# A change to a kernel

A Trainium2 kernel in Tile for eight cores. Each change is traced through the code before it is run; then its result is given, and at the end why.

## The inputs

From the reference program:

~~~python
D_MODEL = 1024
BATCH = 1
SEQ = 256
DEPTH = 1
CHUNK = 64
N_META = 16
POOL_WIDTH = 512
POOL_WINDOWS = (2, 4, 8, 16)
POOL_GROUPS = len(POOL_WINDOWS)
POOL_GROUP_DIM = POOL_WIDTH // POOL_GROUPS
POOL_OUT_DIM = D_MODEL // POOL_GROUPS
CONV_WIDTH = 512
CONV_KERNEL = 31
N_BRANCHES = 2
IN_COLS = POOL_WIDTH + 2 * CONV_WIDTH + N_BRANCHES * D_MODEL
N_EXPERTS = 32
TOP_K = 4
D_EXPERT = D_MODEL
SWIGLU_LIMIT = 7.0
SWIGLU_ALPHA = 1.702
MOE_BLOCK = 256
RMS_EPS = 1e-5
LN_EPS = 1e-5
kernel_name = "hybrid_pool_conformerconv_moe_block"
_drawn_inputs = setup_float32
def setup_float32(seed: int = 0) -> dict:
    key = jax.random.key(0)
    ks = jax.random.split(key, 24)
    f32 = jnp.float32
    n = lambda k, s, sc: jax.random.normal(k, s, f32) * sc
    L_ = DEPTH
    return {
        "x": n(ks[0], (BATCH, SEQ, D_MODEL), 1.0),
        "meta_tokens": n(ks[1], (N_META, D_MODEL), 1.0),
        "norm_mix_g": 1.0 + n(ks[2], (L_, D_MODEL), 0.05),
        "w_in": n(ks[3], (L_, D_MODEL, IN_COLS), D_MODEL ** -0.5),
        "b_in": n(ks[4], (L_, IN_COLS), 0.02),
        "w_pool_grp": n(ks[5], (L_, POOL_GROUPS, POOL_GROUP_DIM, POOL_OUT_DIM), POOL_GROUP_DIM ** -0.5),
        "pool_scale": 1.0 + n(ks[6], (L_, D_MODEL), 0.1),
        "w_dwconv": n(ks[7], (L_, CONV_KERNEL, CONV_WIDTH), CONV_KERNEL ** -0.5),
        "b_dwconv": n(ks[8], (L_, CONV_WIDTH), 0.02),
        "conv_ln_g": 1.0 + n(ks[9], (L_, CONV_WIDTH), 0.05),
        "conv_ln_b": n(ks[10], (L_, CONV_WIDTH), 0.02),
        "w_pw2": n(ks[11], (L_, CONV_WIDTH, D_MODEL), CONV_WIDTH ** -0.5),
        "b_pw2": n(ks[12], (L_, D_MODEL), 0.02),
        "w_out": n(ks[13], (L_, D_MODEL, D_MODEL), D_MODEL ** -0.5),
        "norm_ffn_g": 1.0 + n(ks[14], (L_, D_MODEL), 0.05),
        "router_w": n(ks[15], (L_, D_MODEL, N_EXPERTS), D_MODEL ** -0.5),
        "router_b": n(ks[16], (L_, N_EXPERTS), 0.01),
        "w_gate_up": n(ks[17], (L_, N_EXPERTS, D_MODEL, 2 * D_EXPERT), D_MODEL ** -0.5),
        "b_gate_up": n(ks[18], (L_, N_EXPERTS, 2 * D_EXPERT), 0.02),
        "w_down": n(ks[19], (L_, N_EXPERTS, D_EXPERT, D_MODEL), D_EXPERT ** -0.5),
        "b_down": n(ks[20], (L_, N_EXPERTS, D_MODEL), 0.02),
        "norm_final_g": 1.0 + n(ks[21], (D_MODEL,), 0.05),
    }
def setup_float32(seed=0):
    import zlib
    import numpy as np
    out = dict(_drawn_inputs(seed))
    spreads = {}
    factors = {'b_gate_up': 5.768, 'b_down': 6.568}
    for name, (base, spread) in spreads.items():
        noise = np.random.default_rng([zlib.crc32(name.encode()), seed]).standard_normal(out[name].shape)
        drawn = base * np.exp(spread * noise) if base else spread * noise
        out[name] = __import__('jax').numpy.asarray(drawn.astype(out[name].dtype))
    for name, factor in factors.items():
        out[name] = (out[name] * factor).astype(out[name].dtype)
    return out
def setup_inputs():
    return {k: jnp.asarray(v).astype(jnp.bfloat16) for k, v in setup_float32(0).items()}
~~~

## The kernel

This version passes the check below. Parts that the changes do not touch are left out, as marked.

~~~python
import concourse.bass as bass
from concourse import mybir
from concourse.libnrt import PhysicalAddress, get_dma_mask_from_physical, logical_to_physical_core_id
BF = mybir.dt.bfloat16
F32 = mybir.dt.float32
HF = mybir.dt.float16
ALU = mybir.AluOpType
ACT = mybir.ActivationFunctionType
AX = mybir.AxisListType
C8 = ("core_a", "core_b", "hbm")
RG = [list(range(8))]
D = 1024
NM = 16
L = 272
NE = 4
CAP = 64
EPS = 1e-5
def input_shard_spec():
    return {
        "w_pool_grp": (None, ("core_a", "core_b"), None, "hbm"),
        "pool_scale": (None, C8),
        "w_dwconv": (None, None, C8),
# ... lines 23 to 31 left out
def kernel(tc, ins, outs):
    nc = tc.nc
    out = outs[0]
    def sync_dep(later, earlier, why):
        tc.add_manual_dep(
            later.ins, earlier.ins.name,
            mybir.DependencyInfo(mybir.DependencyClass.Sync, mybir.DependencyReason.DATA),
            reason=why)
    def after(later, earlier):
        tc.add_manual_dep(
            later.ins, earlier.ins.name,
            mybir.DependencyInfo(mybir.DependencyClass.NoSync, mybir.DependencyReason.DATA),
            reason="issue order")
    def later(engine, first):
        class Later:
            def __getattr__(self, name):
                def call(*args, **kw):
                    i_ = getattr(engine, name)(*args, **kw)
                    after(i_, first)
                    return i_
                return call
        return Later()
    import contextlib
    with contextlib.ExitStack() as st:
        cst = st.enter_context(tc.tile_pool(name="cst", bufs=1))
        wp = st.enter_context(tc.tile_pool(name="wp", bufs=2))
        wpc = st.enter_context(tc.tile_pool(name="wpc", bufs=1))
        est = contextlib.ExitStack()
        sb = est.enter_context(tc.tile_pool(name="sb", bufs=1))
        c_all = cst.tile([128, 8, 128], HF, name="c_all")
        mixed_r = sb.tile([128, 256], HF, name="mixed_r")
        recv1 = cst.tile([128, 1024], HF, name="recv1")
        gates = sb.tile([128, 3, 256], HF, name="gates")
        pool_r = sb.tile([64, 256], HF, name="pool_r")
        hn_all = cst.tile([128, 8, 256], HF, name="hn_all")
        g_all = cst.tile([128, 2, 32], F32, name="g_all")
        recv2 = cst.tile([128, 2048], HF, name="recv2")
        o_all = cst.tile([128, 8, 131], F32, name="o_all")
        ones = cst.tile([128, 128], BF, name="ones")
        nc.vector.memset(ones[:], 1.0)
        ident = cst.tile([128, 128], BF, name="ident")
        nc.gpsimd.affine_select(ident[:], ones[:], pattern=[[-1, 128]], base=0, channel_multiplier=1,
                                compare_op=ALU.is_equal, fill=0.0)
        identh = cst.tile([128, 128], HF, name="identh")
        nc.vector.tensor_copy(identh[:], ident[:])
        tri = cst.tile([128, 128], BF, name="tri")
        nc.gpsimd.affine_select(tri[:], ones[:], pattern=[[1, 128]], base=0, channel_multiplier=-1,
                                compare_op=ALU.is_gt, fill=0.0)
        iota1 = cst.tile([128, CAP], F32, name="iota1")
        nc.gpsimd.iota(iota1[:], pattern=[[1, CAP]], base=1, channel_multiplier=0,
                       allow_small_or_imprecise_dtypes=True)
        nhalf = cst.tile([128, 4], F32, name="nhalf")
        nc.vector.memset(nhalf[:], -0.5)
        eps1 = cst.tile([128, 1], F32, name="eps1")
        nc.vector.memset(eps1[:], EPS)
        warm = cst.tile([128, 4], F32, name="warm")
        nc.scalar.activation(warm[:], nhalf[:], ACT.Sigmoid)
        wgu = ins["w_gate_up"]
        wdn = ins["w_down"]
        gu_t, dn_t = [], []
        AHEAD = 12
        sent = []
        def paced(n, **kw):
            i_ = nc.sync.dma_start(**kw)
            at = sent[-1][1] if sent else 0
            done = [j for j, end in sent if end <= at - AHEAD]
            if done:
                sync_dep(i_, done[-1], "pace")
            sent.append((i_, at + n))
        def load_gu(e, pool, ks=range(8)):
            if len(gu_t) == e:
                gu_t.append([])
            for k in ks:
                if k % 2 == 0:
                    t_ = pool.tile([128, 2, 2048], BF, name=f"gu{k}", tag=f"gu{k}")
                    gu_t[e] += [t_[:, 0], t_[:, 1]]
                for h in (slice(0, 1024), slice(1024, 2048)) if e or k else (slice(0, 2048),):
                    paced(4 if e or k else 8, out=gu_t[e][k][:, h], in_=wgu[0, e, k * 128:(k + 1) * 128, h])
        def load_dn(e, pool, pairs=False):
            d_l = []
            for k in range(4):
                if pairs:
                    if k % 2 == 0:
                        t2 = pool.tile([128, 2, 2, 1024], BF, name=f"dnp{k // 2}", tag=f"dnp{k // 2}")
                    t_ = t2[:, k % 2]
                else:
                    t_ = pool.tile([128, 2048], BF, name=f"dn{k}", tag=f"dn{k}")
                    t_ = t_[:].rearrange("p (a n) -> p a n", a=2 if e < NE - 1 else 8)
                d_l.append(t_)
                if e < NE - 1:
                    for a in range(2):
                        paced(4, out=t_[:, a], in_=wdn[0, e, (2 * k + a) * 128:(2 * k + a + 1) * 128, :])
                else:
                    src = wdn[0, e, :, k * 256:(k + 1) * 256].rearrange("(a p) n -> p a n", p=128)
                    for a, b in ((0, 4), (4, 7), (7, 8)) if k == 3 else ((0, 4), (4, 8)):
                        paced(b - a, out=t_[:, a:b], in_=src[:, a:b])
            dn_t.append(d_l)
        xt = [sb.tile([128, D], BF, name=f"x{i}") for i in range(2)]
        xm = sb.tile([NM, D], BF, name="xm", tag="xm")
        w_in = sb.tile([128, 8, 448], BF, name="w_in")
        wi = ins["w_in"][0].rearrange("(k p) n -> p k n", p=128)
        rows = sb.tile([64, 128], BF, name="rows")
        b5 = sb.tile([1, 448], BF, name="b5")
        nc.sync.dma_start(out=xt[0][:], in_=ins["x"][0, 0:128, :])
        nc.sync.dma_start(out=xt[1][:], in_=ins["x"][0, 128:256, :])
        nc.sync.dma_start(out=xm[:], in_=ins["meta_tokens"][:, :])
        load_gu(0, wp, [0])
        pid = nc.sync.partition_id()
        gate0 = (pid // 2) * 256 + (pid % 2) * 1024 + 1536
        nc.sync.dma_start(out=w_in[:, :, 64:128], in_=wi[:, :, bass.ds(512 + pid * 64, 64)])
        nc.sync.dma_start(out=w_in[:, :, 128:192], in_=wi[:, :, bass.ds(1024 + pid * 64, 64)])
        nc.sync.dma_start(out=w_in[:, :, 0:64], in_=wi[:, :, bass.ds(pid * 64, 64)])
        nc.sync.dma_start(out=w_in[:, :, 192:448], in_=wi[:, :, bass.ds(gate0, 256)])
        nc.vector.memset(rows[:], 0.0)
        nc.scalar.dma_start(out=rows[0:8, :], in_=ins["norm_mix_g"][0].rearrange("(r c) -> r c", c=128))
        nc.gpsimd.dma_start(out=rows[32:47, :], in_=ins["w_dwconv"][0, 0:30, :].rearrange("(r two) c -> r (two c)", two=2))
        nc.gpsimd.dma_start(out=rows[47:48, 0:64], in_=ins["w_dwconv"][0, 30:31, :])
        bi = ins["b_in"]
        nc.sync.dma_start(out=b5[:, 0:192].rearrange("o (a c) -> o a c", a=3),
                          in_=bi[:, 0:1536].rearrange("o (a c) -> o a c", a=3)[:, :, bass.ds(pid * 64, 64)])
        nc.sync.dma_start(out=b5[:, 192:448], in_=bi[:, bass.ds(gate0, 256)])
        nc.gpsimd.dma_start(out=rows[16:17, :], in_=ins["pool_scale"][:, :])
        nc.gpsimd.dma_start(out=rows[17:18, :], in_=ins["b_pw2"][:, :])
        nc.gpsimd.dma_start(out=rows[8:16, :], in_=ins["norm_ffn_g"][0].rearrange("(r c) -> r c", c=128))
        bdw = sb.tile([1, 64], BF, name="bdw")
        nc.gpsimd.dma_start(out=bdw[:], in_=ins["b_dwconv"][:, :])
        w_pool = sb.tile([64, 2, 128], BF, name="w_pool")
        nc.gpsimd.dma_start(out=w_pool[:], in_=ins["w_pool_grp"][0, 0].rearrange("(h p) n -> p h n", h=2))
        load_gu(0, wp, range(1, 8))
        load_dn(0, wp)
# ... lines 162 to 164 left out
        ident2 = sb.tile([128, 64], BF, name="ident2")
        nc.vector.tensor_tensor(ident2[:], ident[:, 0:64], ident[:, 64:128], op=ALU.add)
        vpid = nc.vector.partition_id()
        with tc.collective(replica_groups=RG, shared_outs=[c_all[:], gates[:], pool_r[:], mixed_r[:], recv1[:], hn_all[:], g_all[:], recv2[:], o_all[:]],
                           sems=15) as cc:
            s_c, s_r1, s_hn, s_g, s_f0, s_f2, s_f3, s_o0, s_o2, s_o3, s_ga, s_po, s_mx, s_f4, s_o4 = cc.sems
            with tc.psum_pool(name="psA", bufs=8) as pp:
                def bank(dt=F32):
                    n = 512 if dt == F32 else 1024
                    return pp.tile([128, n], dt, name="bank", tag="bank")
                pr_ps = bank(BF)
                nc.tensor.transpose(pr_ps[:, 0:64], rows[:], ident[0:64, 0:64])
                cols = cst.tile([128, 64], F32, name="cols")
                nc.vector.tensor_copy(cols[:], pr_ps[:, 0:64])
                g_mix = lambda k: cols[:, k:k + 1]
                g_ffn = lambda k: cols[:, 8 + k:9 + k]
                onel = sb.tile([1, L], BF, name="onel")
                nc.vector.memset(onel[:], 1.0)
                ss = sb.tile([128, 3], F32, name="ss")
                nc.vector.memset(ss[:], 1.0)
                junk = sb.tile([128, D], BF, name="junk", tag="tA0")
                junk2 = sb.tile([128, D], BF, name="junk2", tag="tA1")
                nc.scalar.activation(junk[:], xt[0][:], ACT.Square, accum_out=ss[:, 0:1])
                nc.vector.scalar_tensor_tensor(out=junk2[:], in0=xt[1][:], scalar=1.0, in1=xt[1][:], op0=ALU.mult,
                                               op1=ALU.mult, accum_out=ss[:, 1:2])
                junk3 = sb.tile([NM, D], BF, name="junk3", tag="tC")
                nc.scalar.activation(junk3[:], xm[:], ACT.Square, accum_out=ss[0:NM, 2:3])
                rs = sb.tile([128, 3], F32, name="rs")
                nc.vector.tensor_scalar(rs[:], ss[:], 1.0 / D, EPS, op0=ALU.mult, op1=ALU.add)
                pow_i = nc.gpsimd.tensor_tensor(rs[:], rs[:], nhalf[:, 0:3], op=ALU.pow)
                wdiag = sb.tile([128, 16, 64], BF, name="wdiag")
                wd_i = nc.gpsimd.tensor_tensor(
                    wdiag[:], ident2[:].unsqueeze(1).to_broadcast([128, 16, 64]),
                    cols[:, 32:48].unsqueeze(2).to_broadcast([128, 16, 64]), op=ALU.mult)
                after(wd_i, pow_i)
                def pool_dma(**kw):
                    after(nc.gpsimd.dma_start(**kw), wd_i)
                w_pw2 = sb.tile([128, 4, 128], BF, name="w_pw2")
                pool_dma(out=w_pw2[:], in_=ins["w_pw2"][0].rearrange("(p k) n -> p k n", k=4))
                lnr = sb.tile([1, 1024], BF, name="lnr")
                gfr = sb.tile([1, 1024], BF, name="gfr", tag="xm")
                pool_dma(out=lnr[:, 0:512], in_=ins["conv_ln_g"][:, :])
                pool_dma(out=lnr[:, 512:1024], in_=ins["conv_ln_b"][:, :])
                pool_dma(out=gfr[:], in_=ins["norm_ffn_g"][:, :])
                w_out = sb.tile([128, 2, 512], BF, name="w_out")
                pool_dma(out=w_out[:], in_=ins["w_out"][0].rearrange("(h p) n -> p h n", h=2))
                rw = sb.tile([128, 8, 32], BF, name="rw")
                pool_dma(out=rw[:], in_=ins["router_w"][0].rearrange("(p k) n -> p k n", k=8))
                rb = sb.tile([1, 32], BF, name="rb")
                pool_dma(out=rb[:], in_=ins["router_b"][:, :])
                bgu = cst.tile([9, NE, 2, 128], BF, name="bgu")
                for gi in range(2):
                    nc.vector.memset(bgu[:, :, gi, :], float(gi))
                pool_dma(out=bgu[0:8], in_=ins["b_gate_up"][0].rearrange("e (g m p) -> m e g p", g=2, p=128))
                e8 = cst.tile([9, 8, 64], BF, name="e8")
                nc.vector.memset(e8[:], 1.0)
                xs = [sb.tile([128, D], HF, name=f"xs{i}", tag=f"tA{i}") for i in range(2)]
                xsm = sb.tile([NM, D], HF, name="xsm", tag="tC")
                nc.vector.tensor_scalar(xs[0][:], xt[0][:], rs[:, 0:1], None, op0=ALU.mult)
                nc.vector.tensor_scalar(xsm[:], xm[:], rs[0:NM, 2:3], None, op0=ALU.mult)
                xs_i = nc.vector.tensor_scalar(xs[1][:], xt[1][:], rs[:, 1:2], None, op0=ALU.mult)
                vector = later(nc.vector, xs_i)
                xT = sb.tile([128, 8, L], HF, name="xT", tag="tD")
                for k in range(8):
                    tp = bank(HF)
                    ks = slice(k * 128, (k + 1) * 128)
                    nc.tensor.transpose(tp[:, 0:NM], xsm[:, ks], identh[0:NM, 0:NM])
                    nc.tensor.transpose(tp[:, NM:NM + 128], xs[0][:, ks], identh[:])
                    nc.tensor.transpose(tp[:, NM + 128:L], xs[1][:, ks], identh[:])
                    if k % 2:
                        nc.scalar.activation(xT[:, k, :], tp[:, 0:L], ACT.Copy, scale=g_mix(k))
                    else:
                        nc.vector.tensor_scalar(xT[:, k, :], tp[:, 0:L], g_mix(k), None, op0=ALU.mult)
                def proj(c0, t0, n=128):
                    ps = bank()
                    nc.tensor.matmul(ps[0:n, 0:L - t0], b5[:, c0:c0 + n], onel[:, t0:L], start=True, stop=False)
                    for k in range(8):
                        nc.tensor.matmul(ps[0:n, 0:L - t0], w_in[:, k, c0:c0 + n], xT[:, k, t0:L],
                                         start=False, stop=k == 7)
                    return ps
                ps_vg = proj(64, 0)
                a2 = sb.tile([128, 288], HF, name="a2")
                nc.vector.memset(a2[:], 0.0)
                sg = sb.tile([128, L], F32, name="sg", tag="sg")
# ... lines 249 to 251 left out
                ptab = cst.tile([128, 8, 4], F32, name="ptab")
# ... lines 253 to 255 left out
                pcoef = cst.tile([128, 4], F32, name="pcoef")
                vpar = vpid % 2
                w_pool2 = sb.tile([64, 2, 128], BF, name="w_pool2")
# ... lines 259 to 261 left out
                for t in range(2):
                    o_ = c_ps[:, t * 64:(t + 1) * 64]
                    nc.tensor.matmul(o_, ones[0:1, :], bdw[:], start=True, stop=False)
                    for pr in range(16):
                        k0 = 2 * pr + t * 128
                        nc.tensor.matmul(o_, a2[:, k0:k0 + 128], wdiag[:, pr, :], start=False, stop=pr == 15)
                c_sb = sb.tile([128, 128], HF, name="c_sb")
# ... lines 269 to 272 left out
                for h in range(2):
                    nc.scalar.activation(gates[:, h, :], proj(192 + h * 128, NM)[:, 0:256], ACT.Sigmoid)
                u = sb.tile([64, L], F32, name="u", tag="u")
                nc.vector.tensor_copy(u[:], ps_u[0:64, 0:L])
                win = [u]
                for i, w in enumerate((1, 2, 4, 8)):
                    s_ = sb.tile([64, L], F32, name=f"win{i}", tag="win", bufs=3)
                    lo = 2 * w - 1
                    nc.vector.tensor_tensor(s_[:, lo:L], win[-1][:, lo:L], win[-1][:, lo - w:L - w], op=ALU.add)
                    win.append(s_)
                dacc = u
                for g in range(4):
                    n_ = sb.tile([64, 256], HF if g == 3 else F32, name=f"dacc{g}", tag="dacc", bufs=2)
                    nc.vector.scalar_tensor_tensor(out=n_[:], in0=win[g + 1][:, NM:L], scalar=pcoef[0:64, g:g + 1],
                                                   in1=u[:, NM:L] if g == 0 else dacc[:], op0=ALU.mult,
                                                   op1=ALU.subtract if g == 0 else ALU.add)
                    dacc = n_
                def to_peer(*moves):
                    for arm in tc.SwitchCoreId([mybir.EngineType.Pool], n=128):
                        peer = logical_to_physical_core_id(arm.logical ^ 1, 0, trn_type="TRN2")
                        to = PhysicalAddress.from_phys(peer)
                        mask = get_dma_mask_from_physical(arm.pa.phys, peer)
                        assert mask == 0xffff
                        for dst, src, sem in moves:
                            cc.remote_dma(dst, src[arm.logical % 2], remote_sem=sem, pid=to.pnc, routing_id=to.rid,
                                          dma_engine_mask=mask)
                    for dst, src, sem in moves:
                        cc.wait_inc(sem, 16, acquire=[dst])
                to_peer((gates[:, 2, :], (gates[:, 1, :], gates[:, 0, :]), s_ga), (pool_r[:], [dacc[:]] * 2, s_po))
                def pool_dma1(**kw):
                    after(nc.gpsimd.dma_start(**kw), e1)
                bdn = cst.tile([NE, D], BF, name="bdn")
                pool_dma1(out=bdn[:], in_=ins["b_down"][0])
                gfin = sb.tile([4, 256], BF, name="gfin")
                pool_dma1(out=gfin[:, 0:128], in_=ins["norm_final_g"][0:512].rearrange("(s f) -> s f", s=4))
                pool_dma1(out=gfin[:, 128:256].rearrange("s (q f) -> s q f", q=2),
                         in_=ins["norm_final_g"][512:1024].rearrange("(q s f) -> s q f", q=2, s=4))
                nc_e8 = nc.gpsimd.affine_select(e8[0:8], e8[0:8], pattern=[[-1, 8], [0, 64]], base=0,
                                                channel_multiplier=1, compare_op=ALU.is_equal, fill=0.0)
                q4 = cst.tile([4, 4, 32], BF, name="q4")
                nc_q4 = nc.gpsimd.affine_select(q4[:], ones[0:4, :].rearrange("a (b c) -> a b c", b=4), pattern=[[-1, 4], [0, 32]], base=0,
                                        channel_multiplier=1, compare_op=ALU.is_equal, fill=0.0)
                after(nc_e8, e1)
                after(nc_q4, e1)
                q4t = cst.tile([4, 2, 4, 16], BF, name="q4t")
                q4t_i = nc.gpsimd.affine_select(q4t[:], ones[0:4, :].rearrange("a (t b c) -> a t b c", t=2, b=4),
                                                pattern=[[0, 2], [-1, 4], [0, 16]], base=0,
                                                channel_multiplier=1, compare_op=ALU.is_equal, fill=0.0)
                after(q4t_i, e1)
                sel = cst.tile([128, 2, 32], HF, name="sel")
                vector.memset(sel[:], 0.0)
                for t in range(2):
                    with nc.allow_low_precision("0/1 sums"):
                        vector.tensor_reduce(out=sel[:, t, t * 16:(t + 1) * 16],
                                                in_=ident[:].rearrange("p (r j) -> p j r", r=8), axis=AX.X, op=ALU.add)
                oddm = sb.tile([128, 2], F32, name="oddm")
                vector.tensor_reduce(out=oddm[:], in_=ident[:].rearrange("p (a h j) -> p h a j", a=4, h=2), axis=AX.XY, op=ALU.add)
                selh = sb.tile([128, 2, 2, 32], HF, name="selh")
                for h in range(2):
                    vector.tensor_scalar(selh[:, h], sel[:], oddm[:, h:h + 1], None, op0=ALU.mult)
                identf = cst.tile([128, 128], F32, name="identf")
                vector.tensor_copy(identf[:], ident[:])
                sel3 = cst.tile([128, 2, 2, 32], F32, name="sel3")
# ... lines 336 to 339 left out
                m4 = sb.tile([128, 128], F32, name="m4")
                id32 = sb.tile([128, 32], F32, name="id32")
# ... lines 342 to 344 left out
                selx = sb.tile([128, 2, 32], BF, name="selx")
# ... lines 346 to 348 left out
                rw32 = sb.tile([128, 8, 32], F32, name="rw32")
                rw_i = nc.gpsimd.tensor_copy(rw32[:], rw[:])
                after(rw_i, e1)
                w_out2 = sb.tile([128, 2, 512], BF, name="w_out2", tag="tD")
# ... lines 353 to 362 left out
                lnf = sb.tile([128, 16], F32, name="lnf")
                lnf_i = nc.scalar.copy(lnf[:], ln_ps[:, 0:16])
                after(nc.scalar.activation(warm[:], nhalf[:], ACT.Silu), lnf_i)
                st6 = sb.tile([128, 2, 6], F32, name="st6")
                mv = sb.tile([128, 2, 2], F32, name="mv")
                cn = sb.tile([128, 2, 512], HF, name="cn", tag="tA0")
                lrs = sb.tile([128, 2], F32, name="lrs")
                cview = c_all[:].rearrange("p r (t c) -> p t r c", t=2)
                ccop = sb.tile([128, 2, 512], HF, name="ccop", tag="tA1")
# ... lines 372 to 380 left out
                sl = sb.tile([128, 4, 256], HF, name="sl", tag="tC")
# ... lines 382 to 391 left out
                m1 = sb.tile([128, 256], F32, name="m1")
                nc.vector.scalar_tensor_tensor(out=m1[:].unsqueeze(1), in0=ya_ps[:, 0:256].unsqueeze(1), scalar=cols[:, 16:17],
                                               in1=gates[:, bass.ds(2 * vpar, 1), :], op0=ALU.mult, op1=ALU.mult)
                m2 = sb.tile([128, 256], F32, name="m2", tag="sg")
                nc.vector.scalar_tensor_tensor(out=m2[:].unsqueeze(1), in0=yb_ps[:, 0:256].unsqueeze(1), scalar=cols[:, 17:18],
                                               in1=gates[:, bass.ds(2 - vpar, 1), :], op0=ALU.add, op1=ALU.mult)
                mixed = sb.tile([128, 256], HF, name="mixed")
                nc.vector.tensor_tensor(mixed[:], m1[:], m2[:], op=ALU.add)
                to_peer((mixed_r[:], [mixed[:]] * 2, s_mx))
                part1 = sb.tile([128, 1024], HF, name="part1", tag="tC")
# ... lines 402 to 414 left out
                gfb = cst.tile([128, 256], F32, name="gfb")
# ... lines 416 to 418 left out
                rbb = sb.tile([32, 32], F32, name="rbb")
# ... lines 420 to 443 left out
                hq = cst.tile([128, 256], F32, name="hq")
                nc.vector.tensor_copy(hq[:], hq_ps[:, 0:256])
                ssq = sb.tile([128, 1], F32, name="ssq")
                hjunk = sb.tile([128, 256], BF, name="hjunk")
                nc.scalar.activation(hjunk[:], hq_ps[:, 0:256], ACT.Square, accum_out=ssq[:])
                hgT = sb.tile([128, 8, 32], F32, name="hgT", tag="u")
# ... lines 450 to 453 left out
                hrs = sb.tile([128, 1], F32, name="hrs")
                nc.vector.tensor_scalar(hrs[:], sm_ps[:, 0:1], 1.0 / D, EPS, op0=ALU.mult, op1=ALU.add)
                nc.gpsimd.tensor_tensor(hrs[:], hrs[:], nhalf[:, 0:1], op=ALU.pow)
                hnq = sb.tile([128, 256], HF, name="hnq")
# ... lines 458 to 464 left out
                lg = sb.tile([32, 32], F32, name="lg")
                nc.vector.scalar_tensor_tensor(out=lg[:], in0=lg_ps[0:32, 0:32], scalar=hrs[0:32, :], in1=rbb[:],
                                               op0=ALU.mult, op1=ALU.add)
                m8 = sb.tile([32, 8], F32, name="m8")
                nc.vector.max(out=m8[:], in_=lg[:])
                nm = sb.tile([32, 1], F32, name="nm")
                nc.vector.tensor_scalar(nm[:], m8[:, 0:1], -1.0, None, op0=ALU.mult)
                ex = sb.tile([32, 32], F32, name="ex")
                nc.scalar.activation(ex[:], lg[:], ACT.Exp, bias=nm[:])
                exm = sb.tile([32, 32], F32, name="exm")
                es = sb.tile([32, 1], F32, name="es")
# ... lines 476 to 478 left out
                gt = sb.tile([32, 32], F32, name="gt")
# ... lines 480 to 484 left out
            wp3 = st.enter_context(tc.tile_pool(name="wp3", bufs=1, reuse_waits="tile"))
            lt = st.enter_context(tc.tile_pool(name="lt", bufs=1, reuse_waits="tile"))
# ... lines 487 to 489 left out
            with tc.psum_pool(name="acc", bufs=1) as pacc, tc.psum_pool(name="pf", bufs=1) as pf, \
                    tc.psum_pool(name="psB", bufs=3) as pp:
                def bank(dt=F32):
                    n = 512 if dt == F32 else 1024
                    return pp.tile([128, n], dt, name="bankB", tag="bankB")
                g4 = lt.tile([128, 2, 4], F32, name="g4")
                nc.vector.tensor_copy(g4[:], g_all[:, :, bass.ds(vpid * 4, 4)])
                g4b = lt.tile([128, 2, 4], BF, name="g4b")
                nc.vector.tensor_copy(g4b[:], g4[:])
                mk = lt.tile([128, 2, 4], BF, name="mk")
# ... lines 500 to 504 left out
                pos = lt.tile([128, 8], F32, name="pos")
                nc.vector.scalar_tensor_tensor(out=pos[:], in0=rk_ps[:, 0:8], scalar=1.0,
                                               in1=mk[:].rearrange("p t e -> p (t e)"), op0=ALU.add, op1=ALU.mult)
                S = lt.tile([128, 8, CAP], HF, name="S")
                nc.vector.tensor_tensor(S[:], iota1[:].unsqueeze(1).to_broadcast([128, 8, CAP]),
                                        pos[:].unsqueeze(2).to_broadcast([128, 8, CAP]), op=ALU.is_equal)
                xg = lt.tile([128, 8, NE * CAP], HF, name="xg")
# ... lines 512 to 522 left out
                sgT = lt.tile([128, NE, 2, 128], HF, name="sgT")
                for t in range(2):
                    Sg = lt.tile([128, NE, 2, CAP], HF, name=f"Sg{t}")
# ... lines 526 to 535 left out
                cntf = lt.tile([1, 8], F32, name="cntf")
                nc.vector.tensor_copy(cntf[:, 0:4], rk_ps[0:1, 8:12])
                nc.vector.tensor_reduce(out=cntf[:, 4:5], in_=rk_ps[0:1, 8:12], axis=AX.X, op=ALU.max)
                cnt_i = lt.tile([1, 8], mybir.dt.int32, name="cnt_i")
                nc.vector.tensor_copy(cnt_i[:, 0:5], cntf[:, 0:5])
                cnt = nc.values_load(cnt_i[0:1, 4:5], min_val=0, max_val=256)
                g4T = lt.tile([4, 2, 128], BF, name="g4T")
# ... lines 543 to 546 left out
                acc = [[pacc.tile([128, 512], F32, name=f"acc{t}{h}") for h in range(2)] for t in range(2)]
# ... lines 548 to 551 left out
                def act(pg, pu, sfx, last=False):
                    n = 1 if sfx else 2
                    ga = lt.tile([128, 512], HF, name="ga" + sfx, bufs=n)
                    nc.vector.tensor_scalar(ga[:], pg[:], 7.0, None, op0=ALU.min)
                    sg_ = lt.tile([128, 512], HF, name="sgm" + sfx, bufs=n)
# ... lines 557 to 559 left out
                    up = lt.tile([128, 512], HF, name="up" + sfx, bufs=n)
                    nc.vector.tensor_scalar(up[:], pu[:], 8.0, -6.0, op0=ALU.min, op1=ALU.max)
                    nc.vector.tensor_tensor(ga[:], up[:], ga[:], op=ALU.mult)
                    av = lt.tile([128, 8, CAP], HF, name="av" + sfx, bufs=n)
# ... lines 564 to 582 left out
                def down(av, dw, sfx=""):
                    py = bank()
                    for k in range(8):
                        for h in range(2):
                            nc.tensor.matmul(py[h * 64:(h + 1) * 64, :], av[:, k, :],
                                             dw[k // 2][:, k % 2, :].rearrange("p (q h f) -> p q h f", h=2,
                                                                                               f=128)[:, :, h, :],
                                             start=k == 0, stop=k == 7, tile_position=(0, h * 64), skip_group_check=True)
                    ysb = lt.tile([128, 512], HF, name="ysb" + sfx, bufs=1 if sfx else 2)
                    nc.scalar.copy(ysb[:], py[:])
                    return ysb
                def combine(sc, ysb):
                    for t in range(2):
                        for h in range(2):
                            nc.tensor.matmul(acc[t][h][:], sc(t)[h * 64:(h + 1) * 64, :],
                                             ysb[h * 64:(h + 1) * 64, :], start=False, stop=False,
                                             tile_position=(h * 64, 0), skip_group_check=True)
                def down_q(c, av, py, k0=0, ks=8, kn=None):
# ... lines 601 to 607 left out
                    yq = lt.tile([128, 128], HF, name="yq", bufs=2)
# ... lines 609 to 613 left out
                def combine_q(c, yq):
                    for t in range(2):
                        for h in range(2):
                            nc.tensor.matmul(acc[t][h][:, c * 128:(c + 1) * 128], sgT[h * 64:(h + 1) * 64, NE - 1, t, :],
                                             yq[h * 64:(h + 1) * 64, :], start=False, stop=True,
                                             tile_position=(h * 64, 0), skip_group_check=True)
                fgu_ = wp.tile([128, 2, 2048], BF, name="gu0", tag="gu0")
                fgu = [fgu_[:, k] for k in range(2)]
                fdn = [wp.tile([128, 2048], BF, name=f"dn{k}", tag=f"dn{k}") for k in range(4)]
                def overflow():
                    with tc.If(cnt > CAP, preferred_fallthrough_block=False), tc.For_i(0, NE, 1) as e:
                        pe = lt.tile([128, 2], F32, name="pe")
                        nc.vector.tensor_copy(pe[:].unsqueeze(2), pos[:].rearrange("p (t e) -> p t e", t=2)[:, :, bass.ds(e, 1)])
                        ge = lt.tile([128, 2], F32, name="ge")
                        nc.vector.tensor_copy(ge[:].unsqueeze(2), g4[:, :, bass.ds(e, 1)])
                        be = lt.tile([9, 2, 128], BF, name="be")
                        nc.vector.tensor_copy(be[:], bgu[:, bass.ds(e, 1)].rearrange("m a g p -> m (a g) p"))
                        ce = nc.values_load(cnt_i[0:1, bass.ds(e, 1)], min_val=0, max_val=256)
                        with tc.For_i(CAP, ce, CAP):
                            nc.vector.tensor_scalar(pe[:], pe[:], -float(CAP), None, op0=ALU.add)
                            So = lt.tile([128, 2, CAP], HF, name="So")
                            nc.vector.tensor_tensor(So[:], iota1[:].unsqueeze(1).to_broadcast([128, 2, CAP]),
                                                    pe[:].unsqueeze(2).to_broadcast([128, 2, CAP]), op=ALU.is_equal)
                            Sgo = lt.tile([128, 2, 2, CAP], HF, name="Sgo")
# ... lines 638 to 646 left out
                            xo = lt.tile([128, 8, CAP], HF, name="xo")
# ... lines 648 to 653 left out
                            sgo = lt.tile([128, 2, 128], HF, name="sgo")
# ... lines 655 to 659 left out
                            with tc.For_i(0, 8, 2) as k:
                                xk = lt.tile([128, 2, CAP], HF, name="xk")
# ... lines 662 to 678 left out
                f_a = pf.tile([128, 512], F32, name="f_a")
                PC = ((0, 512, 0), (512, 256, 65), (768, 256, 98))
                fjunk = lt.tile([128, 128], BF, name="fjunk")
                oq = lt.tile([128, 131], F32, name="oq")
                def residual(p, ps):
                    c0, n, _ = PC[p]
                    for s in range(4):
                        q, o = divmod(c0 + s * n // 4, 256)
                        nc.tensor.matmul(ps[s * 32:(s + 1) * 32, 0:n // 4], identf[:, q * 32:(q + 1) * 32],
                                         hq[:, o:o + n // 4], start=True, stop=False, tile_position=(0, s * 32),
                                         skip_group_check=True)
                def sum_f(p, ps):
                    c0, n, _ = PC[p]
                    for t in range(2):
                        for s in range(4):
                            q, o = divmod(c0 + s * n // 4, 256)
                            o += q * 512 + t * 256
                            nc.tensor.matmul(ps[s * 32:(s + 1) * 32, 0:n // 4], sel[:, t, :], recv2[:, o:o + n // 4],
                                             start=False, stop=t == 1, tile_position=(0, s * 32), skip_group_check=True)
                def send_o(p, ps_sq, ps_g, sem):
                    c0, n, o = PC[p]
                    w = n // 4
                    nc.scalar.activation(fjunk[:, 0:w], ps_sq[:, 0:w], ACT.Square, accum_out=oq[:, o + w // 2:o + w // 2 + 1])
                    nc.vector.tensor_tensor(oq[:, o:o + w // 2].bitcast(BF), ps_g[:, 0:w], gfb[:, c0 // 4:c0 // 4 + w],
                                            op=ALU.mult)
                    r = slice(o, o + w // 2 + 1)
                    return cc.remote_dma_broadcast_einops(o_all[:, :, r], oq[:, r], remote_sem=sem,
                                                          repeat="R (i j) f -> S (R j) i f", sizes={"j": 16})
                def residual3(ps):
                    for t in range(2):
                        for s in range(4):
                            nc.tensor.matmul(ps[t * 64 + (s // 2) * 32:t * 64 + (s // 2) * 32 + 32, 0:64], sel3[:, t, s % 2, :],
                                             hq[:, s * 64:(s + 1) * 64], start=s % 2 == 0, stop=False,
                                             tile_position=(0, t * 64 + (s // 2) * 32), skip_group_check=True)
                def sum_f3(t, ps):
                    for s in (0, 2, 1, 3):
                        o = 1536 + t * 256 + s * 64
                        nc.tensor.matmul(ps[t * 64 + (s // 2) * 32:t * 64 + (s // 2) * 32 + 32, 0:64], sel[:, s % 2, :],
                                         recv2[:, o:o + 64], start=False, stop=s % 2 == 1,
                                         tile_position=(0, t * 64 + (s // 2) * 32), skip_group_check=True)
                def send_o3(t, ps_sq, ps_g, sem):
                    p = slice(t * 64, (t + 1) * 64)
                    nc.scalar.activation(fjunk[p, 0:64], ps_sq[p, 0:64], ACT.Square, accum_out=oq[p, 130:131])
                    nc.vector.tensor_tensor(oq[p, 98:130].bitcast(BF), ps_g[p, 0:64], gfb[p, 192:256], op=ALU.mult)
                    return cc.remote_dma_broadcast_einops(o_all[:, t * 4:(t + 1) * 4, 98:131], oq[p, 98:131], remote_sem=sem,
                                                          repeat="R (i j) f -> S (R j) i f", sizes={"j": 16})
                def send_f(qs, sem):
                    r = slice(qs[0] * 512, (qs[-1] + 1) * 512)
                    return cc.remote_dma_broadcast_einops(
                        recv2[:, r], part2[:, qs[0]:qs[-1] + 1].rearrange("p q t f -> p (q t f)"), remote_sem=sem,
                        rearrange="R (S j) f -> S (R j) f")
                def send_f3(t, sem):
                    o = 1536 + t * 256
                    return cc.remote_dma_broadcast_einops(recv2[:, o:o + 256], part2[:, 3, t], remote_sem=sem,
                                                          rearrange="R (S j) f -> S (R j) f")
                def evac(c0, c1, ts=(0, 1)):
                    for t in ts:
                        for h, cp in ((0, nc.vector.tensor_copy), (1, nc.scalar.copy)):
                            cp(part2[:, c0:c1, t, h * 128:(h + 1) * 128],
                               acc[t][h][:, c0 * 128:c1 * 128].rearrange("p (q f) -> p q f", f=128))
                def keep_warm(n):
                    for _ in range(n):
                        nc.tensor.matmul(f_a[:, 256:512], identh[:], xg[:, 0, :], start=False, stop=True,
                                         skip_group_check=True)
                with tc.manual_schedule(engines={mybir.EngineType.PE}):
                    residual(0, f_a)
                    g = [gate_up(e) for e in range(NE)]
                    run = lambda e: [v for v in g[e]][-1]
                    av0 = run(0)
                    av1 = run(1)
                    y0 = down(av0, dn_t[0])
                    av2 = run(2)
                    combine(lambda t: sgT[:, 0, t, :], y0)
                    y1 = down(av1, dn_t[1])
                    overflow()
                    combine(lambda t: sgT[:, 1, t, :], y1)
                    next(g[3])
                    y2 = down(av2, dn_t[2])
                    av3 = next(g[3])
                    combine(lambda t: sgT[:, 2, t, :], y2)
                    keep_warm(6)
                    part2 = lt.tile([128, 4, 2, 256], HF, name="part2")
                    ps = bank(HF)
                    nc.tensor.transpose(ps[0:64, 0:128], av3[:, 7, :], identh[:])
                    avT = lt.tile([64, 128], HF, name="avT")
                    nc.vector.tensor_copy(avT[:], ps[0:64, 0:128])
# ... lines 765 to 773 left out
                    avS = lt.tile([128, 256], HF, name="avS")
                    nc.vector.tensor_copy(avS[:], ps[:, 0:256])
                    f_b = bank()
                    residual(1, f_b)
                    y2 = down_q(2, av3, bank())
                    py = bank()
# ... lines 780 to 784 left out
                    for t in range(2):
                        for h in range(2):
                            nc.tensor.matmul(acc[t][h][:, 384:512], avS[:, t * 128:(t + 1) * 128],
                                             dn_t[NE - 1][3][:, 7, h * 128:(h + 1) * 128], start=False, stop=False,
                                             skip_group_check=True)
# ... lines 790 to 792 left out
                        evac(3, 4, (t,))
                        inc3.append(send_f3(t, sem))
                    cc.wait_inc(s_f0, inc0, acquire=[recv2[:, 0:1024]])
                    sum_f(0, f_a)
                    inco0 = send_o(0, f_a, f_a, s_o0)
                    f_c, f_d = acc[0]
                    residual3(f_c)
                    residual3(f_d)
                    cc.wait_inc(s_f2, inc2, acquire=[recv2[:, 1024:1536]])
                    sum_f(1, f_b)
                    inco2 = send_o(1, f_b, f_b, s_o2)
                    inco3 = []
                    for t, sf, so in ((0, s_f3, s_o3), (1, s_f4, s_o4)):
                        cc.wait_inc(sf, inc3[t], acquire=[recv2[:, 1536 + t * 256:1792 + t * 256]])
                        sum_f3(t, f_c)
                        sum_f3(t, f_d)
                        inco3.append(send_o3(t, f_c, f_d, so))
                cc.wait_inc(s_o0, inco0, acquire=[o_all[:, :, 0:65]])
                cc.wait_inc(s_o2, inco2, acquire=[o_all[:, :, 65:98]])
                for t, so in ((0, s_o3), (1, s_o4)):
                    cc.wait_inc(so, inco3[t], acquire=[o_all[:, t * 4:(t + 1) * 4, 98:131]])
                ssp = lt.tile([128, 2], F32, name="ssp")
                nc.vector.tensor_reduce(out=ssp[:], in_=o_all[:, :, 64:98:33].rearrange("p (s t) k -> p t s k", t=2),
                                        axis=AX.XY, op=ALU.add)
                nc.vector.tensor_scalar(ssp[:], ssp[:], 1.0 / D, EPS, op0=ALU.mult, op1=ALU.add)
                oo = lt.tile([128, 2, 4, 256], BF, name="oo", tag="xg")
                ov = out[0].rearrange("(t p) d -> p t d", t=2)
                ob = o_all[:].bitcast(BF)
                ob01 = ob.rearrange("p (s t) f -> p t s f", t=2)
                for t in range(2):
                    sst = lt.tile([128, 1], F32, name=f"sst{t}")
                    nc.vector.tensor_reduce(out=sst[:], in_=o_all[:, t * 4:(t + 1) * 4, 130], axis=AX.X, op=ALU.add)
                    nc.scalar.activation(sst[:], sst[:], ACT.Sqrt, scale=1.0 / D, bias=ssp[:, t:t + 1])
                    nc.vector.reciprocal(sst[:], sst[:])
                    nc.vector.tensor_scalar(oo[:, t, 0:2].rearrange("p q (s f) -> p (q s) f", s=2), ob01[:, t, :, 0:128],
                                            sst[:], None, op0=ALU.mult)
                    nc.scalar.activation(oo[:, t, 2].rearrange("p (s f) -> p s f", s=4), ob01[:, t, :, 130:194], ACT.Copy,
                                         scale=sst[:])
                    if t == 0:
                        nc.sync.dma_start(out=ov[:, t, 0:512], in_=oo[:, t, 0:2].rearrange("p q f -> p (q f)"))
                    nc.vector.tensor_scalar(oo[:, t, 3].rearrange("p (s f) -> p s f", s=4),
                                            ob[:, t * 4:(t + 1) * 4, 196:260], sst[:], None, op0=ALU.mult)
                    q = 0 if t else 2
                    nc.sync.dma_start(out=ov[:, t, q * 256:1024], in_=oo[:, t, q:4].rearrange("p q f -> p (q f)"))
~~~

## The check

Each version is built for the chip and then run in the instruction-level simulator with its race detector on. The run must end, and the outputs must be finite and agree with the reference within bounds. A version can fail by a data race, a semaphore race, a deadlock, NaN or inf, wrong values, a read of memory that it has not written, or a refusal by the build. The simulator fills memory that was never written with NaN and refuses most reads of bytes that still belong to an earlier tile. Tile gives a tile its slot at its first write; tiles of one tag take their slots in the order in which the code first writes them, while other ready work may be reordered; a deadlock over slots is found when the kernel is built.

## Change 1, to the kernel above

~~~diff
--- before.py
+++ after.py
@@ -131,6 +131,7 @@
         w_in = sb.tile([128, 8, 448], BF, name="w_in")
         wi = ins["w_in"][0].rearrange("(k p) n -> p k n", p=128)
         rows = sb.tile([64, 128], BF, name="rows")
+        rows0 = sb.tile([8, 128], BF, name="rows0")
         b5 = sb.tile([1, 448], BF, name="b5")
         nc.sync.dma_start(out=xt[0][:], in_=ins["x"][0, 0:128, :])
         nc.sync.dma_start(out=xt[1][:], in_=ins["x"][0, 128:256, :])
@@ -143,7 +144,7 @@
         nc.sync.dma_start(out=w_in[:, :, 0:64], in_=wi[:, :, bass.ds(pid * 64, 64)])
         nc.sync.dma_start(out=w_in[:, :, 192:448], in_=wi[:, :, bass.ds(gate0, 256)])
         nc.vector.memset(rows[:], 0.0)
-        nc.scalar.dma_start(out=rows[0:8, :], in_=ins["norm_mix_g"][0].rearrange("(r c) -> r c", c=128))
+        nc.scalar.dma_start(out=rows0[:], in_=ins["norm_mix_g"][0].rearrange("(r c) -> r c", c=128))
         nc.gpsimd.dma_start(out=rows[32:47, :], in_=ins["w_dwconv"][0, 0:30, :].rearrange("(r two) c -> r (two c)", two=2))
         nc.gpsimd.dma_start(out=rows[47:48, 0:64], in_=ins["w_dwconv"][0, 30:31, :])
         bi = ins["b_in"]
@@ -172,12 +173,18 @@
                 def bank(dt=F32):
                     n = 512 if dt == F32 else 1024
                     return pp.tile([128, n], dt, name="bank", tag="bank")
+                cols = cst.tile([128, 64], F32, name="cols")
+                cols0 = sb.tile([128, 8], F32, name="cols0")
                 pr_ps = bank(BF)
-                nc.tensor.transpose(pr_ps[:, 0:64], rows[:], ident[0:64, 0:64])
-                cols = cst.tile([128, 64], F32, name="cols")
-                nc.vector.tensor_copy(cols[:], pr_ps[:, 0:64])
-                g_mix = lambda k: cols[:, k:k + 1]
+                pr_i = nc.tensor.transpose(pr_ps[:, 0:8], rows0[:], ident[0:8, 0:8])
+                nc.vector.tensor_copy(cols0[:], pr_ps[:, 0:8])
+                g_mix = lambda k: cols0[:, k:k + 1]
                 g_ffn = lambda k: cols[:, 8 + k:9 + k]
+                wm_ps = bank()
+                for _ in range(36):
+                    i_ = nc.tensor.matmul(wm_ps[:, 0:128], ident[:], ones[:], start=True, stop=True)
+                    after(i_, pr_i)
+                    pr_i = i_
                 onel = sb.tile([1, L], BF, name="onel")
                 nc.vector.memset(onel[:], 1.0)
                 ss = sb.tile([128, 3], F32, name="ss")
@@ -192,6 +199,27 @@
                 rs = sb.tile([128, 3], F32, name="rs")
                 nc.vector.tensor_scalar(rs[:], ss[:], 1.0 / D, EPS, op0=ALU.mult, op1=ALU.add)
                 pow_i = nc.gpsimd.tensor_tensor(rs[:], rs[:], nhalf[:, 0:3], op=ALU.pow)
+                xs = [sb.tile([128, D], HF, name=f"xs{i}", tag=f"tA{i}") for i in range(2)]
+                xsm = sb.tile([NM, D], HF, name="xsm", tag="tC")
+                nc.vector.tensor_scalar(xs[0][:], xt[0][:], rs[:, 0:1], None, op0=ALU.mult)
+                nc.vector.tensor_scalar(xsm[:], xm[:], rs[0:NM, 2:3], None, op0=ALU.mult)
+                xs_i = nc.vector.tensor_scalar(xs[1][:], xt[1][:], rs[:, 1:2], None, op0=ALU.mult)
+                vector = later(nc.vector, xs_i)
+                xT = sb.tile([128, 8, L], HF, name="xT", tag="tD")
+                for k in range(8):
+                    tp = bank(HF)
+                    ks = slice(k * 128, (k + 1) * 128)
+                    nc.tensor.transpose(tp[:, 0:NM], xsm[:, ks], identh[0:NM, 0:NM])
+                    nc.tensor.transpose(tp[:, NM:NM + 128], xs[0][:, ks], identh[:])
+                    nc.tensor.transpose(tp[:, NM + 128:L], xs[1][:, ks], identh[:])
+                    if k == 1:
+                        pr_ps = bank(BF)
+                        nc.tensor.transpose(pr_ps[:, 0:64], rows[:], ident[0:64, 0:64])
+                        nc.vector.tensor_copy(cols[:, 8:64], pr_ps[:, 8:64])
+                    if k % 2:
+                        nc.scalar.activation(xT[:, k, :], tp[:, 0:L], ACT.Copy, scale=g_mix(k))
+                    else:
+                        nc.vector.tensor_scalar(xT[:, k, :], tp[:, 0:L], g_mix(k), None, op0=ALU.mult)
                 wdiag = sb.tile([128, 16, 64], BF, name="wdiag")
                 wd_i = nc.gpsimd.tensor_tensor(
                     wdiag[:], ident2[:].unsqueeze(1).to_broadcast([128, 16, 64]),
@@ -218,23 +246,6 @@
                 pool_dma(out=bgu[0:8], in_=ins["b_gate_up"][0].rearrange("e (g m p) -> m e g p", g=2, p=128))
                 e8 = cst.tile([9, 8, 64], BF, name="e8")
                 nc.vector.memset(e8[:], 1.0)
-                xs = [sb.tile([128, D], HF, name=f"xs{i}", tag=f"tA{i}") for i in range(2)]
-                xsm = sb.tile([NM, D], HF, name="xsm", tag="tC")
-                nc.vector.tensor_scalar(xs[0][:], xt[0][:], rs[:, 0:1], None, op0=ALU.mult)
-                nc.vector.tensor_scalar(xsm[:], xm[:], rs[0:NM, 2:3], None, op0=ALU.mult)
-                xs_i = nc.vector.tensor_scalar(xs[1][:], xt[1][:], rs[:, 1:2], None, op0=ALU.mult)
-                vector = later(nc.vector, xs_i)
-                xT = sb.tile([128, 8, L], HF, name="xT", tag="tD")
-                for k in range(8):
-                    tp = bank(HF)
-                    ks = slice(k * 128, (k + 1) * 128)
-                    nc.tensor.transpose(tp[:, 0:NM], xsm[:, ks], identh[0:NM, 0:NM])
-                    nc.tensor.transpose(tp[:, NM:NM + 128], xs[0][:, ks], identh[:])
-                    nc.tensor.transpose(tp[:, NM + 128:L], xs[1][:, ks], identh[:])
-                    if k % 2:
-                        nc.scalar.activation(xT[:, k, :], tp[:, 0:L], ACT.Copy, scale=g_mix(k))
-                    else:
-                        nc.vector.tensor_scalar(xT[:, k, :], tp[:, 0:L], g_mix(k), None, op0=ALU.mult)
                 def proj(c0, t0, n=128):
                     ps = bank()
                     nc.tensor.matmul(ps[0:n, 0:L - t0], b5[:, c0:c0 + n], onel[:, t0:L], start=True, stop=False)
@@ -796,11 +807,14 @@
                     sum_f(0, f_a)
                     inco0 = send_o(0, f_a, f_a, s_o0)
                     f_c, f_d = acc[0]
+                    f_e = acc[1][0]
                     residual3(f_c)
-                    residual3(f_d)
+                    residual(1, f_e)
                     cc.wait_inc(s_f2, inc2, acquire=[recv2[:, 1024:1536]])
                     sum_f(1, f_b)
-                    inco2 = send_o(1, f_b, f_b, s_o2)
+                    sum_f(1, f_e)
+                    residual3(f_d)
+                    inco2 = send_o(1, f_b, f_e, s_o2)
                     inco3 = []
                     for t, sf, so in ((0, s_f3, s_o3), (1, s_f4, s_o4)):
                         cc.wait_inc(sf, inc3[t], acquire=[recv2[:, 1536 + t * 256:1792 + t * 256]])
@@ -814,14 +828,15 @@
                 ssp = lt.tile([128, 2], F32, name="ssp")
                 nc.vector.tensor_reduce(out=ssp[:], in_=o_all[:, :, 64:98:33].rearrange("p (s t) k -> p t s k", t=2),
                                         axis=AX.XY, op=ALU.add)
-                nc.vector.tensor_scalar(ssp[:], ssp[:], 1.0 / D, EPS, op0=ALU.mult, op1=ALU.add)
+                ssp_i = nc.vector.tensor_scalar(ssp[:], ssp[:], 1.0 / D, EPS, op0=ALU.mult, op1=ALU.add)
                 oo = lt.tile([128, 2, 4, 256], BF, name="oo", tag="xg")
                 ov = out[0].rearrange("(t p) d -> p t d", t=2)
                 ob = o_all[:].bitcast(BF)
                 ob01 = ob.rearrange("p (s t) f -> p t s f", t=2)
                 for t in range(2):
                     sst = lt.tile([128, 1], F32, name=f"sst{t}")
-                    nc.vector.tensor_reduce(out=sst[:], in_=o_all[:, t * 4:(t + 1) * 4, 130], axis=AX.X, op=ALU.add)
+                    sst_i = nc.vector.tensor_reduce(out=sst[:], in_=o_all[:, t * 4:(t + 1) * 4, 130], axis=AX.X, op=ALU.add)
+                    after(sst_i, ssp_i)
                     nc.scalar.activation(sst[:], sst[:], ACT.Sqrt, scale=1.0 / D, bias=ssp[:, t:t + 1])
                     nc.vector.reciprocal(sst[:], sst[:])
                     nc.vector.tensor_scalar(oo[:, t, 0:2].rearrange("p q (s f) -> p (q s) f", s=2), ob01[:, t, :, 0:128],
~~~

### Trace

1. The diff, hunk by hunk.
 - Hunk 1: new SBUF tile `rows0` [8,128] BF in pool `sb`.
 - Hunk 2: the `norm_mix_g` DMA on the scalar queue now fills `rows0`, not `rows[0:8]`.
 - Hunk 3: new `cols0` [128,8] F32; `cols` is declared earlier; the first transpose takes `rows0`; `g_mix` reads `cols0`; 36 chained matmuls write a new PSUM tile `wm_ps` (tag `bank`).
 - Hunk 4: the `xs`, `xsm`, `xT` block moves up ahead of `wdiag` (tags tA0, tA1, tC, tD), and the transpose of `rows` plus a copy to `cols[:, 8:64]` sits at `k == 1`.
 - Hunk 5: the old place of that block is removed.
 - Hunk 6: `f_e = acc[1][0]` receives a second copy of part 1; `residual3(f_d)` moves later; `send_o(1, f_b, f_e, s_o2)`.
 - Hunk 7: `ssp_i`, and `after(sst_i, ssp_i)`.

2. `rows` and `rows0`. `rows0` is written whole by one DMA of 8 rows of 128 elements (1024 in all), before its only read, the transpose. `rows[0:8]` now gets only `nc.vector.memset(rows[:], 0.0)`. Rows 8-15, 16, 17, 32-46 and 47 (columns 0-63) still get their DMAs; 18-31, 48-63 and the tail of 47 stay zero. So the later 64-row transpose reads no unwritten byte. The growth is 256 + 32 bytes per partition; the whole total cannot be formed because lines are left out.

3. First transpose. `nc.tensor.transpose(pr_ps[:, 0:8], rows0[:], ident[0:8, 0:8])`: input [8,128] BF, identity [8,8] BF, output [128,8] BF. A transpose writes the input dtype to PSUM; the count 8 is even and starts at column 0, so the two-slot words of a 2-byte transpose pair up. The copy reads exactly columns 0-7 into `cols0`. `g_mix(7)` is `cols0[:, 7:8]`, the last column. Closed.

4. Does anything still read `cols[:, 0:8]`, which is now never written? Printed readers are `g_ffn(k)` (columns 8-15), `cols[:, 16:17]`, `cols[:, 17:18]` and `cols[:, 32:48]`. All lie in `cols[:, 8:64]`, written by the copy at `k == 1`. The values match the old ones, since row r of `rows` still becomes column r. Some lines are left out, but the named accessors give none of them a reason to use columns 0-7.

5. Warm matmuls. `wm_ps[:, 0:128]` is [128,128] F32, 512 bytes of one bank; `ident` and `ones` are BF [128,128], written by Pool and Vector before. Trip 1 is chained after the transpose, trip 2 after trip 1, trip 36 after trip 35: all on the tensor engine, in the direction of program order, so no cycle. Each has `start=True`, which clears the bits over its own bank only. Could that clear another group's bits? The Trainium skill's PSUM page gives the zero region as one bank times the quadrants written, and each `bank()` is a separate bank. No read of `wm_ps` exists, so its release follows the last matmul.

6. Bank slots, 8. First-write order: old `pr_ps` 1, `wm_ps` 2, tp0 3, tp1 4, new `pr_ps` 5, tp2 6, tp3 7, tp4 8, tp5 needs the first release. Old `pr_ps` is released by the `cols0` copy, which depends on the first transpose and so on the scalar DMA and on `ident`. The new `pr_ps` needs `rows`, `ident` and a vector copy. No slot waits on a later one.

7. Does the move form a ring between Pool, Vector and TensorE? The `xs` scalings need `rs`, so `pow_i`. `wd_i` needs `cols`, so the transpose at `k == 1`, so (by the order of first writes in tag `bank`) the transpose of `xsm` into tp1, so `pow_i`. `after(wd_i, pow_i)` points the same way. The DMAs feeding `rows` are traced before `pow_i` and carry no edge to `wd_i`; only `pool_dma` does, and it feeds later weights. The graph is acyclic.

8. Tags after the move. tA0 has `junk`, `xs0`, then `cn`; tA1 `junk2`, `xs1`, `ccop`; tC `junk3`, `xsm`, `sl`, `part1`; tD `xT`, `w_out2`. Each tag's order is unchanged. Tag `xm`: `gfr` overwrites `xm`; its last reader `xsm` is now traced before the `gfr` DMA rather than after it, so the release precedes the write in code order too. `vector = later(nc.vector, xs_i)` is defined before its first printed use at `vector.memset(sel[:], 0.0)`. `rs` is complete before its reads through the pow on Pool.

9. `f_e = acc[1][0]`. Is the accumulator still live when `residual(1, f_e)` writes it? The last printed evacuation is `evac(3, 4, (t,))` for t = 0 and 1, before `send_f3`; both precede in code. The remaining columns' `evac` falls among the partly omitted lines before it, needed already for the `send_f` whose `inc2` is awaited. Vector reads of `acc[1][0]` against a TensorE write are a tracked WAR. The last TensorE writes to `acc` are before those evacuations, so no different-row-tile writes overlap the new ones.

10. Accumulation in `f_e`. PC[1] is (512, 256, 65). For s = 0 to 3, `residual` writes partitions 32s to 32s+31, columns 0-63, `start=True`: one quadrant each, so no quadrant clears another. `sum_f` t = 0 then t = 1 adds without start onto the same columns. For s = 3: c0 + 192 = 704, q = 2, o = 192, so recv2 offset 1216 at t = 0 and 1472 at t = 1, ending at 1536. That lies inside the acquired `recv2[:, 1024:1536]`, and both `sum_f` calls follow that wait. `f_e` thus equals `f_b`.

11. `send_o`. Scalar squares `f_b[:, 0:64]` with its sum to `oq[:, 97]`; Vector multiplies `f_e[:, 0:64]` by `gfb[:, 128:192]` into `oq[:, 65:97]`. Two different banks, so the two engines need no mutual order on PSUM, and the columns of `oq` are disjoint. The broadcast reads 65-97 after both. Semaphore `s_o2` is raised by the same single send, and `inco2` is awaited once.

12. `residual3(f_d)` later. `f_d = acc[0][1]` gets its residual before `sum_f3(0, f_d)`, so its `start=True` matmuls still open the group. Its s = 0 and 2 start matmuls touch separate quadrants, and s = 1 and 3 accumulate. It depends on no semaphore that the delay could starve.

13. `after(sst_i, ssp_i)`. Both are Vector instructions and `ssp_i` comes first. `ssp_i` needs `o_all[:, :, 64:98:33]`, columns 64 and 97, from `s_o0` and `s_o2`; every core sends these before its third part. Nothing in `ssp` waits on `sst`. Both trips only reinforce program order.

14. Weighing. No fault was found. The riskiest new access is the write of `acc[1][0]` as `f_e`, closed by `evac(3, 4, (t,))` coming first and by the tracked WAR; next is the unwritten `cols[:, 0:8]`, closed by `g_mix` reading `cols0`. What remains open is space by 288 bytes and any reader in omitted lines. The forecast is a pass.

Verdict before the run: it passes the check (chance of passing: 89 in 100).

### Result

The version passed the check.

## Why change 1 passed

A near version read memory that it had not written, or went out of bounds:

~~~text
concourse.bass_interp.WorkerFailure: Worker process crashed during simulation: 1 (exit code 1), 2 (exit code 1), 3 (exit code 1), 4 (exit code 1), 5 (exit code 1), 6 (exit code 1), 7 (exit code 1), 8 (exit code 1)
Worker 1 raised RuntimeError: Attempt to read data for sbuf tensor cols_253 (id: 53) accessed memory that's uninitialized
(The other workers' errors are in this exception's `raised`, and on stderr.)
~~~

From that version to this one:

~~~diff
--- before.py
+++ after.py
@@ -200,4 +200,25 @@
                 nc.vector.tensor_scalar(rs[:], ss[:], 1.0 / D, EPS, op0=ALU.mult, op1=ALU.add)
                 pow_i = nc.gpsimd.tensor_tensor(rs[:], rs[:], nhalf[:, 0:3], op=ALU.pow)
+                xs = [sb.tile([128, D], HF, name=f"xs{i}", tag=f"tA{i}") for i in range(2)]
+                xsm = sb.tile([NM, D], HF, name="xsm", tag="tC")
+                nc.vector.tensor_scalar(xs[0][:], xt[0][:], rs[:, 0:1], None, op0=ALU.mult)
+                nc.vector.tensor_scalar(xsm[:], xm[:], rs[0:NM, 2:3], None, op0=ALU.mult)
+                xs_i = nc.vector.tensor_scalar(xs[1][:], xt[1][:], rs[:, 1:2], None, op0=ALU.mult)
+                vector = later(nc.vector, xs_i)
+                xT = sb.tile([128, 8, L], HF, name="xT", tag="tD")
+                for k in range(8):
+                    tp = bank(HF)
+                    ks = slice(k * 128, (k + 1) * 128)
+                    nc.tensor.transpose(tp[:, 0:NM], xsm[:, ks], identh[0:NM, 0:NM])
+                    nc.tensor.transpose(tp[:, NM:NM + 128], xs[0][:, ks], identh[:])
+                    nc.tensor.transpose(tp[:, NM + 128:L], xs[1][:, ks], identh[:])
+                    if k == 1:
+                        pr_ps = bank(BF)
+                        nc.tensor.transpose(pr_ps[:, 0:64], rows[:], ident[0:64, 0:64])
+                        nc.vector.tensor_copy(cols[:, 8:64], pr_ps[:, 8:64])
+                    if k % 2:
+                        nc.scalar.activation(xT[:, k, :], tp[:, 0:L], ACT.Copy, scale=g_mix(k))
+                    else:
+                        nc.vector.tensor_scalar(xT[:, k, :], tp[:, 0:L], g_mix(k), None, op0=ALU.mult)
                 wdiag = sb.tile([128, 16, 64], BF, name="wdiag")
                 wd_i = nc.gpsimd.tensor_tensor(
@@ -226,25 +247,4 @@
                 e8 = cst.tile([9, 8, 64], BF, name="e8")
                 nc.vector.memset(e8[:], 1.0)
-                xs = [sb.tile([128, D], HF, name=f"xs{i}", tag=f"tA{i}") for i in range(2)]
-                xsm = sb.tile([NM, D], HF, name="xsm", tag="tC")
-                nc.vector.tensor_scalar(xs[0][:], xt[0][:], rs[:, 0:1], None, op0=ALU.mult)
-                nc.vector.tensor_scalar(xsm[:], xm[:], rs[0:NM, 2:3], None, op0=ALU.mult)
-                xs_i = nc.vector.tensor_scalar(xs[1][:], xt[1][:], rs[:, 1:2], None, op0=ALU.mult)
-                vector = later(nc.vector, xs_i)
-                xT = sb.tile([128, 8, L], HF, name="xT", tag="tD")
-                for k in range(8):
-                    tp = bank(HF)
-                    ks = slice(k * 128, (k + 1) * 128)
-                    nc.tensor.transpose(tp[:, 0:NM], xsm[:, ks], identh[0:NM, 0:NM])
-                    nc.tensor.transpose(tp[:, NM:NM + 128], xs[0][:, ks], identh[:])
-                    nc.tensor.transpose(tp[:, NM + 128:L], xs[1][:, ks], identh[:])
-                    if k == 1:
-                        pr_ps = bank(BF)
-                        nc.tensor.transpose(pr_ps[:, 0:64], rows[:], ident[0:64, 0:64])
-                        nc.vector.tensor_copy(cols[:, 8:64], pr_ps[:, 8:64])
-                    if k % 2:
-                        nc.scalar.activation(xT[:, k, :], tp[:, 0:L], ACT.Copy, scale=g_mix(k))
-                    else:
-                        nc.vector.tensor_scalar(xT[:, k, :], tp[:, 0:L], g_mix(k), None, op0=ALU.mult)
                 def proj(c0, t0, n=128):
                     ps = bank()
~~~

The place most easily broken is `cols`. After the change its only printed writer is `nc.vector.tensor_copy(cols[:, 8:64], pr_ps[:, 8:64])`, inside the `xT` loop at `k == 1`, while `wd_i` reads `cols[:, 32:48]` on Pool. Tile derives a read-after-write dependency only from a write traced earlier, so the copy must stand above `wd_i` in code order.

In this version the whole `xs`/`xT` block is traced right after `pow_i`, ahead of `wdiag`, so `wd_i` waits for the copy.

The near version differs only in where that block stands: below the `e8` memset, after `wd_i`. There `wd_i` is traced before anything has written `cols`, and the simulator reports a read of `cols_253` as "uninitialized". The message names the tensor, not the reader; the reader is `wd_i`, since no line between the two positions is left out and no other instruction there reads `cols`.

The rule comes from the code's order together with the message. Columns 0-7 stay unwritten, and `g_mix` now reads `cols0`. In the tail, `f_e = acc[1][0]` is rewritten only after `evac(3, 4, (t,))`, and both `sum_f(1, ...)` calls follow `cc.wait_inc(s_f2, inc2, acquire=[recv2[:, 1024:1536]])`.

On a chip. No chip run of this version is shown, and a pass in the simulator leaves that open.

The trace in hindsight. The forecast was right. Step 7 came nearest to deciding it: "`wd_i` needs `cols`, so the transpose at `k == 1`", which holds only because the copy is now traced before `wd_i`; the step treats this as a cycle question and step 14 ranks `acc[1][0]` and columns 0-7 above it.

Step 11 holds on recounting: with `PC[1]` the sum goes to `oq[:, 97]` and the products to `oq[:, 65:97]`, read from two different banks.

Steps 4 and 9 leaned on left-out lines. The pass settles the doubt about space and, on the paths that the simulator ran, the doubt about hidden readers of `cols[:, 0:8]`.

To carry over. When the write of a shared constant tile is moved into a later loop, check that every reader of that tile is still traced after the write, since Tile orders a read only behind writes already in the code.
